# A change to a kernel

A Trainium2 kernel in raw Bass. Each change is traced through the code before it is run; then its result is given, and at the end why.

## The inputs

From the reference program:

~~~python
D_MODEL = 1024
BATCH = 1
SEQ = 256
DEPTH = 1
CHUNK = 64
D_POOL = D_MODEL // 2
POOL_WINDOWS = (2, 4, 8, 16)
POOL_GROUPS = len(POOL_WINDOWS)
POOL_GROUP_DIM = D_POOL // POOL_GROUPS
D_CONV = D_MODEL // 2
CONV_WIDTH = 3
D_IN = D_POOL + 3 * D_CONV + 2 * D_MODEL
N_KEYS = 128
N_EXPERTS = N_KEYS * N_KEYS
PEER_HEADS = 8
PEER_QUERY_DIM = 256
PEER_HALF = PEER_QUERY_DIM // 2
PEER_TOPK = 16
PEER_TOKEN_BLOCK = 128
RMS_EPS = 1e-6
A_HEADS = 8
A_HEAD_DIM = 128
IDX_HEADS = 8
IDX_DIM = 64
TOPK_MAX = 256
Q_BLOCK = 128
REL_BUCKETS = 32
REL_MAX_DIST = 128
B_HEADS = 8
B_HEAD_DIM = D_MODEL // B_HEADS
B_CHUNK = 64
C_HEADS = 4
C_QK_DIM = 256
C_V_DIM = 512
C_CHUNK = 128
N_GROUPS = 4
EXPERTS_PER_GROUP = 8
N_EXPERTS_2 = N_GROUPS * EXPERTS_PER_GROUP
EXPERT_TOPK = 2
D_EXPERT = 512
EPS = 1e-6
A_WIDTH = A_HEADS * A_HEAD_DIM
B_WIDTH = B_HEADS * B_HEAD_DIM
C_QK_WIDTH = C_HEADS * C_QK_DIM
C_V_WIDTH = C_HEADS * C_V_DIM
N_IN = sum(IN_SPLITS)
_drawn_inputs = setup_inputs
def setup_inputs(seed=0):
    out = dict(first_inputs(seed))
    for name, value in second_inputs(seed + 1).items():
        if name != "x":
            out[name + "_2"] = value
    return out
def setup_inputs(seed=0):
    import zlib
    import numpy as np
    out = dict(_drawn_inputs(seed))
    spreads = {}
    factors = {'pool_scale': 2.871,
     'rel_bias_2': 2.79,
     'norm2_g_2': 3.129,
     'hgrn_norm_g_2': 8.0,
     'router_group_b_2': 8.0,
     'router_expert_b_2': 8.0}
    for name, (base, spread) in spreads.items():
        noise = np.random.default_rng([zlib.crc32(name.encode()), seed]).standard_normal(out[name].shape)
        drawn = base * np.exp(spread * noise) if base else spread * noise
        out[name] = jnp.asarray(drawn.astype(out[name].dtype))
    for name, factor in factors.items():
        out[name] = (out[name] * factor).astype(out[name].dtype)
    return out
~~~

## The kernel

This version passes the check below. Parts that the changes do not touch are left out, as marked.

~~~python
from contextlib import ExitStack
import numpy as np
import concourse.bass as bass
from concourse import mybir
F32 = mybir.dt.float32
F32R = mybir.dt.float32r
U32 = mybir.dt.uint32
I32 = mybir.dt.int32
ALU = mybir.AluOpType
ACT = mybir.ActivationFunctionType
AX = mybir.AxisListType
P = 128
RING = 6
HALF = 2048
PARTS = 4
# ... lines 16 to 24 left out
class Queue:
# ... lines 26 to 28 left out
    def wait(self, *tokens):
        for t in tokens:
# ... lines 31 to 36 left out
            if self.met.get(sem.name, 0) < value:
                self.met[sem.name] = value
                self.ops.append(lambda e, s=sem, v=value: e.wait_ge(s, v))
    def last(self):
        return (self.sem, self.count) if self.count else None
    def do(self, fn, *tokens):
        if self.linked:
            self.wait(self.last())
        self.wait(*tokens)
        self.count += 1
        self.ops.append(lambda e: fn(e).then_inc(self.sem, 1))
        return (self.sem, self.count)
    def plain(self, fn, *tokens):
        self.wait(*tokens)
        self.ops.append(fn)
    def dma(self, group, fn, *tokens):
        self.wait(*tokens)
        group.count += 16
        self.ops.append(lambda e: fn(e).then_inc(group.sem, 16))
# ... lines 56 to 59 left out
class Chunk:
    def __init__(self, n, src, sems):
        self.n, self.src, self.slot = n, src, n % RING
        self.tok = (sems[n % RING], 16 * (n // RING + 1))
        self.done = None
class Bank:
    def __init__(self, ap):
        self.ap, self.free = ap, None
class Part:
    def __init__(self, chunk, view, eng):
        self.chunk, self.view, self.eng = chunk, view, eng
class Splitter:
    def __init__(self, T, A, chunk, bufs):
        self.T, self.A, self.chunk, self.bufs = T, A, chunk, bufs
        self.free = [None] * len(bufs)
        self.parts, self.taken, self.made = [], 0, 0
    def expect(self, srcs, engines, cut):
        for src in srcs:
            c = self.chunk(src)
            c.done = []
# ... lines 80 to 85 stand in the diff
    def ahead(self, n):
        while self.made < min(n, len(self.parts)):
            self.split(self.made)
            self.made += 1
    def take(self):
        n = self.taken
        self.taken += 1
        self.ahead(n + PARTS)
        return self.parts[n]
    def split(self, n):
# ... lines 96 to 102 stand in the diff
                         self.free[i])
        p.chunk.done += [a, p.tok]
    def give(self, p, token):
        self.free[self.parts.index(p) % PARTS] = token
def free_dims(ap, *dims):
    return bass.AP(tensor=ap.tensor, offset=ap.offset, ap=[list(ap.ap[0])] + [list(d) for d in dims])
def build(nc, a, out):
    ctx = ExitStack()
    with ctx:
# ... lines 112 to 117 left out
        grow = [sb(f"g{i}", 1024) for i in range(4)]
        cid = sb("cid", 144)
        st = sb("st", 64)
        banks = [Bank(ctx.enter_context(nc.psum_tensor(f"ps{i}", [P, 512], F32))[:, :]) for i in range(8)]
        mod_d = nc.dram_tensor("mod_scratch", [6, 1024], F32, kind="Internal").ap()
        rr_d = nc.dram_tensor("rr_scratch", [8, 512], F32, kind="Internal").ap()
        ring_sems = [sem(f"s_ring{i}") for i in range(RING)]
        V = Queue(sem("s_dve"), True)
        A = Queue(sem("s_act"), True)
        G = Queue(sem("s_pool"), True)
        T = Queue(sem("s_pe"), False)
# ... lines 129 to 131 left out
        def chunk(src):
            c = Chunk(len(chunks), src, ring_sems)
            chunks.append(c)
            c.ap = ring[c.slot][:, :]
            return c
        def halves(src):
            return [src[:, 0:HALF], src[:, HALF:2 * HALF]]
        def pair(src, n):
            return [src[2 * n], src[2 * n + 1]]
        usable = list(range(8))
        turn = [0]
        def bank():
            b = banks[usable[turn[0] % len(usable)]]
            turn[0] += 1
            return b
        scopes = [ExitStack()]
        names = [0]
        def ar(n, dt=F32):
            names[0] += 1
            return scopes[-1].enter_context(nc.sbuf_tensor(f"t{names[0]}", [P, n], dt))[:, :]
        def inner():
            scopes.append(ExitStack())
        def leave():
            scopes.pop().close()
        def barrier():
            toks = [q.last() for q in (T, A, V, G)]
            for q in (T, A, V, G):
                q.wait(*toks)
            return toks
        def split_bufs():
            return [(ar(1024, F32R), ar(1024, F32R)) for _ in range(PARTS)]
        def r3(ap, n):
            return ap.rearrange("p (a b) -> p a b", a=n)
        def mm(o, l, r, start, stop):
            return lambda e: e.matmul(o, l, r, start=start, stop=stop)
# ... lines 167 to 174 left out
        t_x0 = row_load(A, g_x, 0, a["g_mix"][0, :])
# ... lines 176 to 178 left out
        pgw = ar(512)
        invc = ar(1024)
        pcs = ar(4)
# ... lines 182 to 192 left out
        def rmsnorm(src, g, dst, junk, cols, *toks, tiles=(0, 1)):
            first, end = tiles[0], tiles[-1] + 1
            ss, (ms, sq, r, t) = st[:, 0:2], (st[:, 2 * i + first:2 * i + end] for i in range(1, 5))
            for tt in tiles:
                s = A.do(lambda e, tt=tt: e.activation(junk, src[:, tt, :], ACT.Square,
                                                       accum_out=ss[:, tt:tt + 1]), *toks)
            m = V.do(lambda e: e.tensor_scalar(ms, ss[:, first:end], 1.0 / cols, 1e-6, ALU.mult, ALU.add), s)
            s = A.do(lambda e: e.activation(sq, ms, ACT.Sqrt), m)
            inv_sqrt(r, sq, ms, t, s)
            for tt in tiles:
                k = V.do(lambda e, tt=tt: e.scalar_tensor_tensor(
                    out=dst[:, tt, :], in0=src[:, tt, :], scalar=st[:, 6 + tt:7 + tt], in1=g,
                    op0=ALU.mult, op1=ALU.mult), *toks)
            return k
# ... lines 207 to 216 left out
        def transposes(src, dst, nk, *toks):
            got = []
# ... lines 219 to 233 left out
        def transposes_split(src, hi, lo, nk, *toks):
            got = []
            for kp in range(nk // 2):
                b = bank()
                for kk in range(2):
                    for tt in range(2):
                        o = b.ap[:, kk * 256 + tt * 128:kk * 256 + tt * 128 + 128]
                        i = src[:, tt, (2 * kp + kk) * 128:(2 * kp + kk + 1) * 128]
                        f = (lambda e, o=o, i=i: e.transpose(o, i, ident))
                        if kk and tt:
                            t = T.do(f, *toks)
                        else:
                            T.plain(f, b.free, *toks)
                h, l, ps = hi[:, 2 * kp:2 * kp + 2, :], lo[:, 2 * kp:2 * kp + 2, :], r3(b.ap, 2)
                k = A.do(lambda e, h=h, ps=ps: e.activation(h, ps, ACT.Copy), t)
                b.free = V.do(lambda e, h=h, l=l, ps=ps: e.tensor_tensor(l, ps, h.bitcast(F32), ALU.subtract), k)
                got.append(b.free)
            return got[-1]
        def proj_t(sp, rhs, evac, *toks):
            xh, xl = rhs
            for half in range(2):
                b = bank()
                for j in range(2):
                    p = sp.take()
                    o = b.ap[:, j * 256:j * 256 + 256]
                    for k in range(8):
                        T.plain(mm(o, p.lo[:, k, :], xh[:, k, :], k == 0, False), p.tok, b.free, *toks)
                    for k in range(8):
                        T.plain(mm(o, p.hi[:, k, :], xl[:, k, :], False, False))
                    for k in range(8):
                        f = mm(o, p.hi[:, k, :], xh[:, k, :], False, k == 7)
# ... lines 265 to 268 left out
                    sp.give(p, t)
                    if j == 1:
                        b.free = evac(half, b.ap, t)
                    yield
        def proj_n(sp, lhs, evac, *toks):
            xh, xl = lhs
            bs = [bank(), bank()]
            for q in range(4):
                p = sp.take()
                ts = []
                for tt in range(2):
                    rows = slice(tt * 128, tt * 128 + 128)
                    for kk in range(2):
                        k, w = 2 * q + kk, slice(kk * 512, kk * 512 + 512)
                        T.plain(mm(bs[tt].ap, xh[:, k, rows], p.hi[:, w], k == 0, False), p.tok, bs[tt].free, *toks)
                        T.plain(mm(bs[tt].ap, xl[:, k, rows], p.hi[:, w], False, False))
                        f = mm(bs[tt].ap, xh[:, k, rows], p.lo[:, w], False, k == 7)
                        if kk == 1:
                            ts.append(T.do(f))
                        else:
                            T.plain(f)
                sp.give(p, ts[1])
                if q == 3:
                    for tt in range(2):
                        bs[tt].free = evac(tt, bs[tt].ap, ts[tt])
                yield
        def go(gen, beside=lambda: None):
            for _ in gen:
                beside()
        hT = (r3(ar(2048, F32R), 8), r3(ar(2048, F32R), 8))
        hN_f = ar(2048)
        hN = r3(hN_f, 2)
# ... lines 301 to 307 stand in the diff
        sp = Splitter(T, A, chunk, split_bufs())
        msum = [ar(512) for _ in range(2)]
        modr = [ar(512) for _ in range(2)]
        c_ada = []
        def ada_chunks(n):
            return [chunk(src) for src in halves(a["ada_w_2"][n])]
        c_ada = []
# ... lines 315 to 330 stand in the diff
        t_om = [None, None]
        def modulation(first, c_ada, msum, modr, adab, *toks):
            t_am = [None, None]
            ended = []
            def summed(n, i):
                b = bank()
                T.plain(mm(b.ap[0:1, :], one, msum[i], True, False), c_ada[n - first][1].done, b.free, t_ones)
                t_am[i] = T.do(mm(b.ap[0:1, :], ident[0:12, n:n + 1], adab[0:12, :], False, True), *toks)
                return b
            def stored(n, i, b):
                b.free = A.do(lambda e: e.activation(modr[i][0:1, :], b.ap[0:1, :], ACT.Copy), t_am[i], t_om[i])
                t_om[i] = A.dma(g_md[i], lambda e: e.dma_start(
                    mod_d[n // 2:n // 2 + 1, n % 2 * 512:n % 2 * 512 + 512], modr[i][0:1, :]), b.free)
            for n, cs_ in enumerate(c_ada, first):
                i = n % 2
                for k in range(8):
                    c = cs_[k // 4]
                    w = r3(c.ap, 4)[:, k % 4, :]
                    if k == 0:
                        V.do(lambda e, i=i, w=w: e.tensor_scalar(msum[i], w, csg[:, 0:1], None, ALU.mult),
                             c.tok, t_cs, t_am[i], *toks)
                    else:
                        c.done = V.do(lambda e, i=i, w=w, k=k: e.scalar_tensor_tensor(
                            out=msum[i], in0=w, scalar=csg[:, k:k + 1], in1=msum[i], op0=ALU.mult, op1=ALU.add), c.tok)
                    if n > first and k == 3:
                        ended.append(summed(n - 1, 1 - i))
                    if n > first and k == 6:
# ... lines 358 to 365 left out
        def pour(n=2):
            for _ in range(n):
                next(ada, None)
        pre = {}
        for name, dst, off in (("p", pp[0], 16), ("c", cu, 2), ("b", zb, 0), ("v", zv, 0)):
            def evac(half, ps, t, dst=dst, off=off, name=name):
                k = copy_out(1, dst[:, 2 * half:2 * half + 2, off:off + 256], r3(ps, 2), t)
                pre.setdefault(name, []).append(k)
                return k
            go(proj_t(sp, hT, evac, ht), pour)
        for lv in range(4):
            d = 1 << lv
            lo = 2 * d - 1
            V.do(lambda e, lv=lv, d=d, lo=lo: e.tensor_tensor(
                pp[lv + 1][:, :, lo:272], pp[lv][:, lv > 0:, lo:272], pp[lv][:, lv > 0:, lo - d:272 - d], ALU.add),
                pre["p"], z1)
# ... lines 382 to 403 stand in the diff
            for k in (1, 2):
# ... lines 405 to 411 stand in the diff
            def make():
                for n in range(2):
                    def evac(half, ps, t, n=n):
                        k = A.do(lambda e: e.activation(dst[:, 4 * n + 2 * half:4 * n + 2 * half + 2, :], r3(ps, 2),
                                                        ACT.Sigmoid), t, free)
                        got.append(k)
# ... lines 418 to 452 stand in the diff
            for n in range(2):
                b = bank()
                for k in range(8):
                    c = c_wo[n][k // 4]
                    f = mm(b.ap, mT[:, k, tt * 128:tt * 128 + 128], r3(c.ap, 4)[:, k % 4, :], k == 0, k == 7)
                    T.wait(c.tok, b.free, t_m)
                    if k % 4 == 3:
                        c.done = t = T.do(f)
                    else:
                        T.plain(f)
                xs = x[:, tt, n * 512:n * 512 + 512]
                b.free = V.do(lambda e, b=b, xs=xs: e.tensor_tensor(xs, xs, b.ap, ALU.add), t)
            t_h2 = rmsnorm(x, grow[1][:, :], r3(hold, 2), pf_f, 1024, V.last(), tiles=(tt,))
# ... lines 466 to 470 left out
        hN = r3(hold, 2)
# ... lines 472 to 475 left out
        S = S_f.rearrange("p (t h k) -> p t h k", t=2, h=16)
# ... lines 477 to 487 left out
        ab = [ar(256) for _ in range(2)]
# ... lines 489 to 492 left out
        hT = (r3(ar(2048, F32R), 8), r3(ar(2048, F32R), 8))
        rb, ohb, rrs = ar(8), ar(512), ar(512)
        sp = Splitter(T, A, chunk, split_bufs())
        sk_f = ar(2048)
        for n in range(4):
            sp.expect(pair(a["w_q"], n), [G], "cols")
# ... lines 499 to 504 left out
        ht = transposes_split(hN, hT[0], hT[1], 8, t_h2)
# ... lines 506 to 510 left out
        def picks(tt, q):
            o, first = tt * 256 + 64 * q, tt * 128 + 32 * q
            fr = slice(first, first + 32)
# ... lines 514 to 549 left out
        def softmax(tt, q):
            first = tt * 128 + 32 * q
# ... lines 552 to 595 left out
        b.free = t_bt = A.do(lambda e, b=b: e.activation(rrs[0:8, :], b.ap[0:8, :], ACT.Copy), t)
# ... lines 597 to 624 left out
        got = {}
# ... lines 626 to 641 left out
        def add_picks(tt):
            for n in range(2):
                xs, b = x[:, tt, n * 512:n * 512 + 512], sums[tt][n]
                b.free = V.do(lambda e, b=b, xs=xs: e.tensor_tensor(xs, xs, b.ap, ALU.add), t_sum[tt])
        sums = [[bank(), bank()] for _ in range(2)]
        free = {bk: bk.free for bks in sums for bk in bks}
# ... lines 648 to 654 left out
        for c0 in range(0, 256, 2):
# ... lines 656 to 663 left out
            k = V.do(lambda e, c0=c0: e.tensor_tensor(wts[:, c0:c0 + 2], wts[:, c0:c0 + 2], act[:, c0:c0 + 2], ALU.mult),
                     got["act", c0])
            for col in range(c0, c0 + 2):
                s, i, tt = got[col][0], col % 4, col // 128
                d = A.do(lambda e, i=i, col=col: e.activation(diag[i], ident, ACT.Copy, scale=wts[:, col:col + 1]),
# ... lines 669 to 672 left out
            if c0 % 128 == 126:
                t_sum[c0 // 128] = T.last()
# ... lines 675 to 683 left out
        hT = (r3(ar(2048, F32R), 8), r3(ar(2048, F32R), 8))
        mT = r3(ar(2048), 8)
        sg = r3(hold, 8)
        rel = ar(512)
        tmp = r3(rel, 2)
        sp = Splitter(T, A, chunk, split_bufs())
        def run_t(dst, n, toks_out, fn=ACT.Copy):
            def evac(half, ps, t):
                d = dst[:, 4 * n + 2 * half:4 * n + 2 * half + 2, :]
                k = A.do(lambda e: e.activation(d, r3(ps, 2), fn), t)
                toks_out.append(k)
                return k
            return proj_t(sp, hT, evac, ht)
        def run_n(dst, n, toks_out):
            def evac(tt, ps, t):
                d = dst[:, tt, n * 512:n * 512 + 512]
                k = A.do(lambda e: e.activation(d, ps, ACT.Copy), t)
                toks_out.append(k)
                return k
            return proj_n(sp, hT, evac, ht)
        def run_silu(dst, toks_out, free, fix=None):
            def evac(tt, ps, t):
                d = dst[tt]
                k = A.do(lambda e: e.activation(d, ps, ACT.Sigmoid), t, free)
                k = V.do(lambda e: e.tensor_tensor(d, d, ps, ALU.mult), k)
                k2 = V.do(lambda e: e.tensor_tensor(r3(d, 4), r3(d, 4), fix, ALU.mult)) if fix is not None else k
                toks_out.append(k2)
                return k
            return proj_n(sp, hT, evac, ht)
        def wire(names):
            raw = {}
            for name in names:
                kind, src = name[0], name[1]
                if kind == "t":
# ... lines 718 to 723 stand in the diff
        GV, GG = [G, V], [G]
        wa, wb, wc = a["w_branch_a_2"], a["w_branch_b_2"], a["w_branch_c_2"]
        def t_(eng, *ns):
            return [("t", pair(w2, n), eng) for n in ns]
        def n_(eng, *ns):
            return [("n", pair(w2, n), eng) for n in ns]
        raw = wire(t_([V], 4) + t_(GG, 0, 1, 2, 3) + n_(GG, 5, 6) + t_(GG, 27) + t_(GV, 28)
                   + [("raw", [wa[n] for n in range(4)], "a")]
# ... lines 732 to 750 stand in the diff
        aq, ak = r3(aq_f, 8), r3(ak_f, 8)
        iq = r3(ar(1024), 4)
        ikE, ikO = ar(256), ar(256)
        iw = r3(ar(16), 2)
        bias = [r3(ar(8 * 128), 8), r3(ar(8 * 256), 8)]
        Ls = [ar(8 * 128), ar(8 * 256)]
        sc = [ar(128), ar(256)]
        sc2 = [ar(128), ar(256)]
# ... lines 759 to 767 left out
        ht = transposes_split(r3(hold, 2), hT[0], hT[1], 8, t_hold)
        z1 = G.do(lambda e: e.memset(ikE, 0.0))
        z2 = G.do(lambda e: e.memset(ikO, 0.0))
        g_rev = group("rev")
        t_aq, t_av, t_iq, t_oa = [], [], [], []
# ... lines 773 to 779 left out
        k = A.do(lambda e: e.activation(wsh, wsm, ACT.Copy), t_ga)
        t_ws = V.do(lambda e: e.tensor_tensor(wsl, wsm, wsh.bitcast(F32), ALU.subtract), k)
        go(run_t(aq, 0, t_aq))
        w3h, w3l = r3(wsh, 8), r3(wsl, 8)
        b = bank()
        for k in range(8):
            o = b.ap[:, 0:256]
            T.plain(mm(o, w3h[:, k, 0:128], hT[0][:, k, :], k == 0, False), t_ws, b.free)
            T.plain(mm(o, w3h[:, k, 0:128], hT[1][:, k, :], False, False))
            f = mm(o, w3l[:, k, 0:128], hT[0][:, k, :], False, k == 7)
# ... lines 790 to 793 left out
        A.do(lambda e, b=b: e.activation(ikE[0:64, :], b.ap[0:64, 0:256], ACT.Copy), t, z1)
        b.free = t_ik = A.do(lambda e, b=b: e.activation(ikO[64:128, :], b.ap[64:128, 0:256], ACT.Copy), t, z2)
        b = bank()
        iwT = sc2[1][0:8, :]
        for k in range(8):
            o = b.ap[0:8, 0:256]
            T.plain(mm(o, w3h[:, k, 128:136], hT[0][:, k, :], k == 0, False), b.free)
            T.plain(mm(o, w3h[:, k, 128:136], hT[1][:, k, :], False, False))
            f = mm(o, w3l[:, k, 128:136], hT[0][:, k, :], False, k == 7)
# ... lines 803 to 806 left out
        b.free = t = A.do(lambda e, b=b: e.activation(iwT, b.ap[0:8, 0:256], ACT.Copy, scale=IDX_SCALE), t)
        b = bank()
        T.plain(mm(b.ap[:, 0:8], iwT[:, 0:128], ident[0:8, 0:8], True, True), b.free, t)
        t = T.do(mm(b.ap[:, 8:16], iwT[:, 128:256], ident[0:8, 0:8], True, True))
        b.free = t_iw = V.do(lambda e, b=b: e.tensor_copy(iw, r3(b.ap[:, 0:16], 2)), t)
# ... lines 812 to 851 left out
        for tt in range(2):
            hs = 4 >> tt
            for hq in range(8 // hs):
                b = bank()
                bs = bias[tt][:, hq * hs:hq * hs + hs, :]
# ... lines 857 to 863 left out
        for tt in range(2):
            n = 128 * (tt + 1)
            qs = slice(tt * 128, tt * 128 + 128)
            L3 = r3(Ls[tt], 8)
            for hp in range(4):
                b = bank()
# ... lines 870 to 883 left out
            t_L = V.do(lambda e, L3=L3, n=n, tt=tt: e.tensor_tensor(
                L3, L3, free_dims(mx[:, 24 * tt:24 * tt + 8], [1, 8], [0, n]), ALU.subtract))
        t_lg = T.last()
        t_sm = {}
        t_sg, make_a = gates(sp, sg, None, ht)
# ... lines 889 to 899 left out
        oaT = r3(ak_f, 8)
        for tt in range(2):
            L3 = r3(Ls[tt], 8)
            t_pt = []
            for s in range(tt + 1):
                for hq in range(2):
                    b = bank()
# ... lines 907 to 914 left out
                    t_pt.append(b.free)
            for hq in range(2):
                b = bank()
                for j in range(4):
                    h = 4 * hq + j
                    for s in range(tt + 1):
                        f = mm(b.ap[:, j * 128:j * 128 + 128], av[:, s, h * 128:h * 128 + 128], PT[tt][s][:, h, :],
                               s == 0, s == tt)
                        if j == 3 and s == tt:
                            t = T.do(f)
                        else:
# ... lines 926 to 932 stand in the diff
        bq, bk, bb, E, Gt = (ar(2048) for _ in range(5))
        bl = Gt
        bi, bg = r3(ar(2048), 2), r3(ar(2048), 2)
        acc = ar(2048)
        accx = E[:, 0:1024]
        masks = ar(8 * 128).bitcast(I32)
        lbt = ar(40)
# ... lines 940 to 949 left out
        G.do(lambda e, E=E: e.memset(E, 1.0))
        t_rm = G.do(lambda e, E=E: e.memset(free_dims(E, [64, 32]), 0.0))
        t_az = G.do(lambda e, acc=acc: e.memset(acc, 0.0))
        V.do(lambda e: e.tensor_tensor(lbt[:, 8:16], lbt[:, 0:8], lbt[:, 0:8], ALU.subtract), t_gb)
        k = A.do(lambda e: e.activation(lbt[:, 16:24], lbt[:, 8:16], ACT.Exp), V.last())
        V.do(lambda e: e.reciprocal(lbt[:, 24:32], lbt[:, 16:24]), k)
        V.do(lambda e: e.tensor_tensor(lbt[:, 24:32], lbt[:, 24:32], lbt[:, 16:24], ALU.mult))
        V.do(lambda e: e.tensor_tensor(lbt[:, 24:32], lbt[:, 24:32], lbt[:, 24:32], ALU.subtract))
# ... lines 958 to 961 left out
        V.do(lambda e, bk=bk: e.tensor_tensor(b3(bk), b3(bk), om_b, ALU.mult), t_bf)
        V.do(lambda e, bk=bk: e.tensor_tensor(b3(bk), b3(bk), lb_b, ALU.add))
        t_f = V.do(lambda e, bl=bl, bk=bk: e.tensor_scalar(bl, bk, 2.0 ** -63, None, ALU.max))
        V.do(lambda e, bk=bk: e.tensor_scalar(bk, bk, -1.0, 1.0, ALU.mult, ALU.add))
# ... lines 966 to 968 left out
        t_b = V.do(lambda e, bb=bb, E=E, bl=bl: e.tensor_tensor_scan(bb, E, bl, 0.0, ALU.mult, ALU.add), k, t_rm)
        go(run_t(b3(bq), 1, t_bq))
        G3, acc3 = b3(Gt), r3(acc, 16)
        t_sg, make_b = gates(sp, sg, t_m, ht)
# ... lines 973 to 979 left out
        def fill(n):
            for _ in range(n):
# ... lines 982 to 986 left out
        def products(hf, lhs, rhs, *toks):
            bs = []
            for q in range(2 * hf, 2 * hf + 2):
                b = bank()
                for j in range(4):
                    h, half = (4 * q + j) // 2, j % 2
# ... lines 993 to 1043 left out
        V.do(lambda e: e.tensor_tensor(E4[:, :, 0, :], free_dims(bls[:, 0:8], [1, 8], [0, 64]), B4[:, :, 0, :], ALU.subtract), A.last())
        V.do(lambda e: e.tensor_tensor(E4[:, :, 1, :], v8(lastc(1)), B4[:, :, 1, :], ALU.subtract))
# ... lines 1046 to 1050 left out
        V.do(lambda e, E=E, Gt=Gt, bk=bk: e.tensor_tensor(hv(Gt, 0), hv(E, 0), hv(bk, 0), ALU.mult), k, t_mm)
# ... lines 1052 to 1054 left out
        for q in range(2):
            b = bank()
# ... lines 1057 to 1064 left out
            t_ax.append(b.free)
        oN = r3(bq, 2)
        sqj = bk
        t_fin = [T.last(), V.last()]
        bg_f = bg.rearrange("p a b -> p (a b)")
        k = A.do(lambda e, Gt=Gt: e.activation(Gt, bg_f, ACT.Sigmoid), t_fin, t_bg)
        V.do(lambda e, Gt=Gt: e.tensor_tensor(bg_f, bg_f, Gt, ALU.mult), k)
        V.do(lambda e: e.tensor_tensor(r3(bg_f, 16), r3(bg_f, 16), free_dims(hg, [0, 16], [1, 128]), ALU.mult), t_gb)
        t_on = []
        for tt in range(2):
            for q in range(2):
                b = bank()
                for j in range(4):
                    h = 4 * q + j
                    o = b.ap[:, j * 128:j * 128 + 128]
                    v = slice(h * 128, h * 128 + 128)
# ... lines 1081 to 1088 left out
                t_on.append(b.free)
        V.do(lambda e, sqj=sqj, bq=bq: e.tensor_tensor(sqj, bq, bq, ALU.mult), t_on)
        h_ss, h_ms, h_sq, h_r, h_t = (sst[:, 16 * i:16 * i + 16] for i in range(5))
        V.do(lambda e, sqj=sqj: e.tensor_reduce(h_ss, r3(sqj, 16), AX.X, ALU.add))
        t_e = V.do(lambda e: e.tensor_scalar(h_ms, h_ss, 1.0 / 128, 1e-6, ALU.mult, ALU.add))
        for _ in filler:
            pass
        k = A.do(lambda e: e.activation(h_sq, h_ms, ACT.Sqrt), t_e)
        inv_sqrt(h_r, h_sq, h_ms, h_t, k)
        V.do(lambda e, bq=bq: e.tensor_tensor(r3(bq, 16), r3(bq, 16), free_dims(h_r, [1, 16], [0, 128]), ALU.mult))
# ... lines 1099 to 1105 stand in the diff
        cq, ck_ = ar(2048), ar(2048)
        ocT = r3(ar(16 * 256), 16)
        rt1, rt2 = ar(1024), ar(1024)
        at0, at1 = r3(ar(1024), 4), r3(ar(512), 4)
        cv = [r3(ar(1024), 2) for _ in range(2)]
        cg = [r3(ar(1024), 2) for _ in range(2)]
        oc = [r3(rt1, 2), r3(rt2, 2)]
        tab = ar(1536)
# ... lines 1114 to 1122 left out
        for src in (cq, ck_):
# ... lines 1124 to 1131 left out
            V.do(lambda e, s0=s0: e.tensor_tensor(s0, u0, s0, ALU.subtract))
            V.do(lambda e, s1=s1: e.tensor_tensor(s1, s1, cosb, ALU.mult))
            t_rot.append(V.do(lambda e, s1=s1: e.tensor_tensor(s1, s1, u1, ALU.add)))
# ... lines 1135 to 1137 left out
        t_oc = []
        turned = None
        t_cv, t_cg = {}, {}
        def values(h):
            i = h % 2
            t_cv[h], t_cg[h] = [], []
            def evac_v(tt, ps, t):
                k = A.do(lambda e, o=cv[i][:, tt, :]: e.activation(o, ps, ACT.Copy), t, cv_free[i])
                t_cv[h].append(k)
                return k
            go(proj_n(sp, hT, evac_v))
            go(run_silu([cg[i][:, tt, :] for tt in range(2)], t_cg[h], cg_free[i]))
        values(0)
        for h in range(4):
            b = bank()
# ... lines 1153 to 1164 left out
            t_at.append(b.free)
        for h in range(4):
# ... lines 1167 to 1169 left out
            bs = []
            for tt in range(2):
                b = bank()
# ... lines 1173 to 1177 left out
                k = A.do(lambda e, b=b, tt=tt: e.activation(sjunk, b.ap[:, :], ACT.Square,
                                                            accum_out=cst_[:, tt:tt + 1]), t, V.last())
                bs.append(b)
            cv_free[i] = t
            ms, sq, r_, t_ = (cst_[:, 8 * q:8 * q + 2] for q in range(1, 5))
            k = V.do(lambda e, ms=ms: e.tensor_scalar(ms, cst_[:, 0:2], 1.0 / 512, 1e-6, ALU.mult, ALU.add), k)
            k = A.do(lambda e, ms=ms, sq=sq: e.activation(sq, ms, ACT.Sqrt), k)
            inv_sqrt(r_, sq, ms, t_, k)
            for tt in range(2):
                bs[tt].free = k = V.do(lambda e, tt=tt, i=i, b=bs[tt], r_=r_: e.scalar_tensor_tensor(
                    out=oc[i][:, tt, :], in0=b.ap[:, :], scalar=r_[:, tt:tt + 1], in1=cg[i][:, tt, :],
                    op0=ALU.mult, op1=ALU.mult), oc_free[i], t_cg[h])
            cg_free[i] = k
            t_oc += transposes(oc[i], ocT[:, 4 * h:4 * h + 4, :], 4, k)
# ... lines 1192 to 1198 stand in the diff
                b = bank()
                for k in range(8):
                    c = raw["o"][2 * n + k // 4]
                    f = mm(b.ap, mT[:, k, tt * 128:tt * 128 + 128], r3(c.ap, 4)[:, k % 4, :], k == 0, k == 7)
                    T.wait(c.tok, b.free, t_m)
                    if k % 4 == 3:
                        c.done = t = T.do(f)
                    else:
                        T.plain(f)
                xs = x[:, tt, n * 512:n * 512 + 512]
                b.free = V.do(lambda e, b=b, n=n: e.tensor_tensor(
                    rel, b.ap, grow[0][:, n * 512:n * 512 + 512], ALU.mult), t, t_gt1)
                V.do(lambda e, xs=xs: e.tensor_tensor(xs, xs, rel, ALU.add))
            rmsnorm(x, grow[1][:, :], hN, rt1, 1024, V.last(), tiles=(tt,))
            t_hn = V.do(lambda e, tt=tt: e.tensor_tensor(hN[:, tt, :], hN[:, tt, :], grow[2][:, :], ALU.add), t_sh)
        t_g2 = row_load(A, g_r[0], 0, mod_d[5, :], V.last())
        leave()
        toks = barrier()
        leave()
        inner()
        hT = r3(ar(2048), 8)
# ... lines 1220 to 1233 left out
        sgb = [ar(512) for _ in range(2)]
        hge = [ar(512) for _ in range(2)]
        hgT = [(r3(ar(512, F32R), 4), r3(ar(512, F32R), 4)) for _ in range(2)]
        bufs = split_bufs()
        yg = [ar(1024) for _ in range(2)]
# ... lines 1239 to 1245 left out
        ht = transposes(hN, hT, 8, t_hn)
        def weights(T, A, chunk, engines, at_first):
            sp = Splitter(T, A, chunk, bufs)
            for src, ex in ([("eg", 0), ("eu", 0)] + [(src, ex + (src != "ed")) for ex in range(32)
                                                      for src in ("eg", "eu", "ed") if ex + (src != "ed") < 32]):
                sp.expect(halves(a[src][ex]), engines if sp.parts else at_first, "rows")
            sp.ahead(PARTS)
            return sp
        sp = weights(T, A, chunk, [V], [G])
        b = bank()
# ... lines 1256 to 1264 left out
        b.free = V.do(lambda e, b=b: e.tensor_tensor(lg3, r3(b.ap[:, 0:72], 2), free_dims(rbb, [0, 2], [1, 36]), ALU.add), t, t_go)
# ... lines 1266 to 1287 left out
        V.do(lambda e, b=b: e.tensor_scalar(pos[:, 0:8], b.ap[:, 0:8], 1.0, None, ALU.add), t)
        V.do(lambda e: e.tensor_tensor(pos[:, 0:8], pos[:, 0:8], sc4[:, 16:24], ALU.mult))
        V.do(lambda e: e.tensor_scalar(pos[:, 0:8], pos[:, 0:8], -1.0, None, ALU.add))
        b.free = V.do(lambda e, b=b: e.tensor_reduce(cnt[:, 0:1], b.ap[:, 8:12], AX.X, ALU.max))
# ... lines 1292 to 1330 left out
        def experts(T, V, A, sp, first):
            done = {}
# ... lines 1333 to 1377 left out
            def up(ex, between):
                g = ex // 8
                hb, sb_ = hge[ex % 2], sgb[ex % 2]
                got = []
# ... lines 1382 to 1416 left out
                b.free = done["hT", ex] = V.do(lambda e, b=b: e.tensor_tensor(
                    hl, r3(b.ap, 4), hh.bitcast(F32), ALU.subtract), k, done.get(("d", ex - 2)))
# ... lines 1419 to 1442 left out
            def back(g):
                for tt in range(2):
                    for n in range(2):
# ... lines 1446 to 1449 left out
                        xs = x[:, tt, n * 512:n * 512 + 512]
# ... lines 1451 to 1465 left out
        for p in range(1, 256 // CAP):
# ... lines 1467 to 1470 left out
            sems2 = [sem(f"s_ring{i}_{p}") for i in range(RING)]
# ... lines 1472 to 1483 left out
            for q in (T2, V2, A2):
                q.wait(T2.last(), V2.last(), A2.last())
# ... lines 1486 to 1504 left out
        def load(e, cs, before):
            for c in cs:
                if c.n >= RING:
                    done = cs[c.n - RING].done
# ... lines 1509 to 1513 left out
                e.dma_start(c.ap, c.src).then_inc(c.tok[0], 16)
        @block.sync
        def _(e):
# ... lines 1517 to 1522 left out
        def _(e):
            run(e, T.ops)
        @block.vector
        def _(e):
            run(e, V.ops)
        @block.scalar
        def _(e):
            run(e, A.ops)
        @block.gpsimd
        def _(e):
            run(e, G.ops)
def constants():
# ... lines 1535 to 1540 left out
    c[:, C_COS:C_COS + 256] = np.cos(ang)
    c[:, C_SIN:C_SIN + 256] = np.sin(ang)
    s, t = np.arange(128)[:, None], np.arange(256)[None, :]
    for h in range(4):
        g = np.log(1.0 - 2.0 ** (-5.0 - h))
        d = np.where(t >= s, np.exp((t - s) * g), 0.0) * (256.0 ** -0.5)
        c[:, C_DEC + h * 256:C_DEC + h * 256 + 256] = d
    for g, w in enumerate((2, 4, 8, 16)):
        c[:, C_INV + g * 256:C_INV + g * 256 + 256] = 1.0 / np.minimum(np.arange(256) + 1, w)
    rel = np.maximum(255 - np.arange(512), 0)
    relf = np.maximum(rel, 1).astype(np.float32)
    large = 16 + (np.log(relf / np.float32(16)) / np.float32(np.log(8.0)) * np.float32(16)).astype(np.int32)
    bucket = np.where(rel < 16, rel, np.minimum(large, 31))
    c[bucket, C_OH + np.arange(512)] = 1.0
    c[:, C_OH + 512:C_OH + 640] = np.eye(128)[::-1]
    c[:, C_MOE:C_MOE + 128] = np.arange(128)
    c[:, C_MOE + 128:C_MOE + 256] = np.triu(np.ones((128, 128)), 1)
    c[:, C_MOE + 256:C_MOE + 384] = 1.0
    m = np.zeros((P, 8, 128), np.int32)
    s, t = np.arange(128)[:, None], np.arange(128)[None, :]
# ... lines 1561 to 1564 left out
    return c, m.reshape(P, 1024)
def kernel(**inputs):
    import concourse.bacc as bacc
    from concourse.bass_utils import run_bass_kernel_spmd
    i = {k: np.asarray(v) for k, v in inputs.items()}
    def cols(w, cw=512):
        k, n = w.shape
        return w.reshape(k // 128, 128, n // cw, cw).transpose(2, 1, 0, 3).reshape(n // cw, 128, -1)
    def rows(w):
        k, n = w.shape
        return w.reshape(k // 128, 128, n).transpose(1, 0, 2).reshape(128, -1)
    w2 = i["w_in_2"][0]
    offs = np.cumsum([0, 1024, 1024, 1024, 512, 64, 8] + [1024] * 4 + [1024, 1024, 2048, 2048] + [1024] * 3)
    aq, ak, av, iq, ik, iw, bq, bf, bi, bg, cq, ck, cv, cg, ga, gb, gc = (
        w2[:, offs[n]:offs[n + 1]] for n in range(17))
    pairs = lambda w: w.reshape(1024, 4, 128, 2).transpose(0, 1, 3, 2).reshape(1024, 1024)
    big = np.concatenate([aq, ak, iq, av, bq, bf, bi, bg, pairs(cq), pairs(ck), cv, cg, ga, gb, gc], axis=1)
    big = np.concatenate([
        cols(big[:, n * 512:n * 512 + 512], 256) if n not in (5, 6, 11, 12, 13, 14, *range(19, 27))
        else rows(big[:, n * 512:n * 512 + 512]).reshape(128, 2, 2048).transpose(1, 0, 2) for n in range(33)])
    wc = i["w_branch_c_2"][0]
    cst, masks = constants()
    arrays = {
        "x": i["x"], "cst": cst, "masks": masks,
        "g_mix": i["g_mix"], "g_ffn": i["g_ffn"], "g_final": i["g_final"],
        "w_in": cols(i["w_in"][0], 256),
        "pgw": i["pool_group_w"][0].transpose(1, 0, 2).reshape(128, 512),
        "pcs": i["pool_scale"][0].reshape(4, 128).T,
        "cvw": i["conv_w"][0].reshape(3, 4, 128).transpose(2, 0, 1).reshape(128, 12),
        "wbp": cols(i["w_branch_pool"][0]), "wbc": cols(i["w_branch_conv"][0]),
        "w_out": cols(i["w_out"][0]), "w_q": cols(i["w_q"][0], 256),
        "skT": i["sub_keys"][0].transpose(3, 0, 1, 2).reshape(128, 2048),
        "expert_uv": np.concatenate([i["expert_u"][0], i["expert_v"][0]], axis=1),
        "c_2": i["c_2"].reshape(8, 128).T, "ada_w_2": cols(i["ada_w_2"][0]), "ada_b_2": i["ada_b_2"],
        "norm1_g_2": i["norm1_g_2"], "norm2_g_2": i["norm2_g_2"], "final_norm_g_2": i["final_norm_g_2"],
        "w_in_2": big, "w_small": rows(np.concatenate([ik, ik, iw], axis=1)),
# ... lines 1601 to 1607 stand in the diff
        "eg": i["expert_w_gate_2"][0].reshape(32, 8, 128, 512).transpose(0, 2, 1, 3).reshape(32, 128, 4096),
        "eu": i["expert_w_up_2"][0].reshape(32, 8, 128, 512).transpose(0, 2, 1, 3).reshape(32, 128, 4096),
        "ed": i["expert_w_down_2"][0].reshape(32, 4, 128, 1024).transpose(0, 2, 1, 3).reshape(32, 128, 4096),
    }
    nc = bacc.Bacc("TRN2", target_bir_lowering=False, num_devices=1)
    feed, aps = {}, {}
    for name, v in arrays.items():
        feed["in_" + name] = np.ascontiguousarray(v)
        aps[name] = nc.dram_tensor("in_" + name, v.shape, mybir.dt.from_np(v.dtype), kind="ExternalInput").ap()
    out = nc.dram_tensor("out_0", (1, 256, 1024), F32, kind="ExternalOutput").ap()
# ... lines 1618 to 1620 left out
~~~

## The check

Each version is built for the chip and then run in the instruction-level simulator with its race detector on. The run must end, and the outputs must be finite and agree with the reference within bounds. A version can fail by a data race, a semaphore race, a deadlock, NaN or inf, wrong values, a read of memory that it has not written, or a refusal by the build. The simulator fills memory that was never written with NaN and refuses most reads of bytes that still belong to an earlier tile.

## Change 1, to the kernel above

~~~diff
--- before.py
+++ after.py
@@ -80,6 +80,8 @@
             for q in range(2):
                 if cut == "cols":
                     v = c.ap.rearrange("p (k n) -> p k n", k=8)[:, :, q * 128:q * 128 + 128]
+                elif cut == "wide":
+                    v = c.ap.rearrange("p (k n) -> p k n", k=4)[:, :, q * 256:q * 256 + 256]
                 else:
                     v = c.ap[:, q * 1024:q * 1024 + 1024]
                 self.parts.append(Part(c, v, engines[len(self.parts) % len(engines)]))
@@ -96,7 +98,7 @@
         p, i = self.parts[n], n % PARTS
         hi, lo = self.bufs[i]
         if p.view.ndim == 3:
-            hi, lo = (t.rearrange("p (k n) -> p k n", k=8) for t in (hi, lo))
+            hi, lo = (t.rearrange("p (k n) -> p k n", k=p.view.shape[1]) for t in (hi, lo))
         p.hi, p.lo = hi, lo
         a = self.A.do(lambda e: e.activation(hi, p.view, ACT.Copy), p.chunk.tok, self.free[i])
         p.tok = p.eng.do(lambda e: e.tensor_tensor(lo, p.view, hi.bitcast(F32), ALU.subtract), a, p.chunk.tok,
@@ -301,7 +303,8 @@
         pf_f = ar(1024)
         pp = [r3(ar(n * 272), n) for n in (4, 4, 3, 2, 1)]
         cu = r3(ar(4 * 258), 4)
-        zb, zv, aT, bT = (r3(ar(1024), 4) for _ in range(4))
+        zb, zv = (r3(ar(1024), 4) for _ in range(2))
+        abT = tuple(r3(ar(1024, F32R), 4) for _ in range(2))
         pf, cy = r3(pf_f, 4), zv
         mT = r3(ar(2048), 8)
         tmp = r3(ar(512), 2)
@@ -315,16 +318,18 @@
         for n in range(6):
             sp.expect(pair(a["w_in"], n), [G, V], "cols")
             c_ada.append(ada_chunks(n))
-        c_wbp = [chunk(a["wbp"][n]) for n in range(2)]
+        sp.expect(pair(a["wbp"], 0), [G, V], "wide")
         for n in range(6, 8):
             sp.expect(pair(a["w_in"], n), [G, V], "cols")
             c_ada.append(ada_chunks(n))
-        c_wbc = [chunk(a["wbc"][n]) for n in range(2)]
+        sp.expect(pair(a["wbc"], 0), [G, V], "wide")
         c_wo = [[chunk(src) for src in halves(a["w_out"][n])] for n in range(2)]
         t_ones = G.do(lambda e: e.memset(one, 1.0))
         z1 = G.do(lambda e: e.memset(pp[0][:, :, 0:16], 0.0))
         z2 = G.do(lambda e: e.memset(cu[:, :, 0:2], 0.0))
-        ht = transposes_split(hN, hT[0], hT[1], 8, rmsnorm(x, grow[0][:, :], hN, pf_f, 1024, t_x0))
+        k = rmsnorm(x, grow[0][:, :], hN, pf_f, 1024, t_x0)
+        sp.ahead(PARTS)
+        ht = transposes_split(hN, hT[0], hT[1], 8, k)
         k = A.do(lambda e: e.activation(csg, cs, ACT.Sigmoid), c_tok)
         t_cs = V.do(lambda e: e.tensor_tensor(csg, csg, cs, ALU.mult), k)
         g_md = [group(f"mod{i}") for i in range(2)]
@@ -382,22 +387,6 @@
             V.do(lambda e, lv=lv: e.tensor_tensor(pf[:, lv, :], pp[lv + 1][:, 0, 16:272],
                                                   invc[:, lv * 256:lv * 256 + 256], ALU.mult))
         t_pf = V.do(lambda e: e.tensor_tensor(pf, pf, pp[0][:, :, 16:272], ALU.subtract))
-        t_a = []
-        for half in range(2):
-            b = bank()
-            for j in range(2):
-                g = 2 * half + j
-                f = mm(b.ap[:, j * 256:j * 256 + 256], pgw[:, g * 128:g * 128 + 128], pf[:, g, :], True, True)
-                if j:
-                    t = T.do(f)
-                else:
-                    T.plain(f, t_pf, b.free)
-            for j in range(2):
-                g = 2 * half + j
-                k = A.do(lambda e, g=g, j=j, b=b: e.activation(aT[:, g, :], b.ap[:, j * 256:j * 256 + 256],
-                                                               ACT.Copy, scale=pcs[:, g:g + 1]), t)
-            b.free = k
-            t_a.append(k)
         V.do(lambda e: e.tensor_tensor(cu[:, :, 2:258], cu[:, :, 2:258], zv, ALU.mult), pre["c"], pre["v"], z2)
         for g in range(4):
             V.do(lambda e, g=g: e.tensor_scalar(cy[:, g, :], cu[:, g, 0:256], cvw[:, g:g + 1], None, ALU.mult))
@@ -405,7 +394,7 @@
                 V.do(lambda e, g=g, k=k: e.scalar_tensor_tensor(
                     out=cy[:, g, :], in0=cu[:, g, k:k + 256], scalar=cvw[:, 4 * k + g:4 * k + g + 1],
                     in1=cy[:, g, :], op0=ALU.mult, op1=ALU.add))
-        t_b = V.do(lambda e: e.tensor_tensor(bT, cy, zb, ALU.mult), pre["b"])
+        t_b = V.do(lambda e: e.tensor_tensor(cy, cy, zb, ALU.mult), pre["b"])
         sg = r3(hN_f, 8)
         def gates(sp, dst, free, *toks):
             got = []
@@ -418,35 +407,60 @@
                         return k
                     yield from proj_t(sp, hT, evac, *toks)
             return got, make()
-        def branch(c, tmp, kts, blks, sgs, tsg, m0, first, *toks):
-            m_ = mT[:, m0:m0 + 2, :]
-            b = bank()
-            for j, blk in enumerate(blks):
-                for n, (l, r) in enumerate(kts(blk)):
-                    f = mm(b.ap[:, j * 256:j * 256 + 256], l, r, n == 0, n == len(kts(blk)) - 1)
-                    if j == 1 and n == len(kts(blk)) - 1:
+        def pooled():
+            got = []
+            for half in range(2):
+                b = bank()
+                for j in range(2):
+                    g = 2 * half + j
+                    f = mm(b.ap[:, j * 256:j * 256 + 256], pgw[:, g * 128:g * 128 + 128], pf[:, g, :], True, True)
+                    if j:
                         t = T.do(f)
                     else:
-                        T.plain(f, c, b.free, *toks)
+                        T.plain(f, t_pf, b.free)
+                for j in range(2):
+                    g = 2 * half + j
+                    ps, sc = b.ap[:, j * 256:j * 256 + 256], pcs[:, g:g + 1]
+                    k = A.do(lambda e, g=g, ps=ps, sc=sc: e.activation(abT[0][:, g, :], ps, ACT.Copy, scale=sc), t)
+                    b.free = V.do(lambda e, g=g, ps=ps, sc=sc: e.scalar_tensor_tensor(
+                        out=abT[1][:, g, :], in0=ps, scalar=sc, in1=abT[0][:, g, :].bitcast(F32),
+                        op0=ALU.mult, op1=ALU.subtract), k)
+                    got.append(b.free)
+            return got
+        def conved(*toks):
+            k = A.do(lambda e: e.activation(abT[0], cy, ACT.Copy), *toks)
+            return [V.do(lambda e: e.tensor_tensor(abT[1], cy, abT[0].bitcast(F32), ALU.subtract), k)]
+        def block_pair(p, b, xs, first, last, *toks):
+            xh, xl = xs
+            terms = [(p.lo, xh), (p.hi, xl), (p.hi, xh)]
+            for j in range(2):
+                o, cs_ = b.ap[:, j * 256:j * 256 + 256], slice(j * 128, j * 128 + 128)
+                for i, (w, y) in enumerate(terms):
+                    for k in range(4):
+                        f = mm(o, w[:, k, cs_], y[:, k, :], first and i == 0 and k == 0, last and i == 2 and k == 3)
+                        if j == 1 and i == 2 and k == 3:
+                            t = T.do(f)
+                        else:
+                            T.plain(f, p.tok, b.free if first else None, *toks)
+            return t
+        def gated(b, t, m0, sgs, tsg, first):
+            m_ = mT[:, m0:m0 + 2, :]
             if first:
-                k = V.do(lambda e: e.tensor_tensor(m_, sgs, r3(b.ap[:, :], 2), ALU.mult), t, tsg)
-                b.free = k
+                b.free = k = V.do(lambda e: e.tensor_tensor(m_, sgs, r3(b.ap, 2), ALU.mult), t, tsg)
             else:
-                b.free = V.do(lambda e: e.tensor_tensor(tmp, sgs, r3(b.ap[:, :], 2), ALU.mult), t, tsg)
+                b.free = V.do(lambda e: e.tensor_tensor(tmp, sgs, r3(b.ap, 2), ALU.mult), t, tsg)
                 k = V.do(lambda e: e.tensor_tensor(m_, m_, tmp, ALU.add))
-            return t, k
+            return k
         t_m = None
-        for br, (c, rhs, toks) in enumerate(((c_wbp, aT, t_a), (c_wbc, bT, t_b))):
+        for br in range(2):
             t_sg, make = gates(sp, sg, t_m)
             go(make, pour)
+            toks = conved(T.last(), t_b) if br else pooled()
             for q in range(4):
-                w = r3(c[q // 2].ap, 4)
-                t, t_m = branch(c[q // 2].tok, tmp,
-                                lambda blk, w=w, rhs=rhs: [(w[:, k, blk * 128:blk * 128 + 128], rhs[:, k, :])
-                                                           for k in range(4)],
-                                (q % 2 * 2, q % 2 * 2 + 1), sg[:, 2 * q:2 * q + 2, :], t_sg[q],
-                                2 * q, br == 0, toks)
-                c[q // 2].done = t
+                b, p = bank(), sp.take()
+                t = block_pair(p, b, abT, True, True, toks)
+                sp.give(p, t)
+                t_m = gated(b, t, 2 * q, sg[:, 2 * q:2 * q + 2, :], t_sg[q], br == 0)
                 if br:
                     pour(1)
         for tt in range(2):
@@ -718,6 +732,8 @@
                     sp.expect(src, name[2], "cols")
                 elif kind == "n":
                     sp.expect(src, name[2], "rows")
+                elif kind == "w":
+                    sp.expect(src, name[2], "wide")
                 else:
                     raw.setdefault(name[2], []).extend(chunk(v) for v in src)
             return raw
@@ -732,19 +748,20 @@
                    + t_(GV, 9, 10, 7, 8) + n_(GV, 11, 12) + n_(GG, 13, 14) + t_(GG, 29, 30)
                    + [("raw", [wb[n] for n in range(4)], "b")]
                    + t_(GV, 15, 16, 17, 18) + n_(GV, 19, 23, 20, 24, 21, 25, 22, 26) + t_(GV, 31, 32)
-                   + [("raw", [wc[n] for n in range(8)], "c")]
+                   + [("w", pair(wc, n), GV) for n in range(4)]
                    + [("raw", halves(a["w_out_2"][n]), "o") for n in range(2)])
-        def merge(cks, oT, nk, first, toks, t_sg):
-            for u in range(4):
-                cs_ = cks[u * (nk // 8):(u + 1) * (nk // 8)]
-                ws_ = [r3(c.ap, 8) for c in cs_]
-                t, k = branch([c.tok for c in cs_], tmp,
-                              lambda blk: [(ws_[kk // 8][:, kk % 8, blk * 128:blk * 128 + 128], oT[:, kk, :])
-                                           for kk in range(nk)],
-                              (0, 1), sg[:, 2 * u:2 * u + 2, :], t_sg[u], 2 * u, first, toks)
-                for c in cs_:
-                    c.done = t
-            return k
+        def merge(cks, oT, first, toks, t_sg):
+            for u, c in enumerate(cks):
+                b, w = bank(), r3(c.ap, 8)
+                for j in range(2):
+                    for k in range(8):
+                        f = mm(b.ap[:, j * 256:j * 256 + 256], w[:, k, j * 128:j * 128 + 128], oT[:, k, :], k == 0, k == 7)
+                        if j == 1 and k == 7:
+                            c.done = t = T.do(f)
+                        else:
+                            T.plain(f, c.tok, b.free, *toks)
+                t = gated(b, t, 2 * u, sg[:, 2 * u:2 * u + 2, :], t_sg[u], first)
+            return t
         inner()
         toks = [T.last(), A.last(), V.last(), G.last()]
         aq_f, ak_f = ar(2048), ar(2048)
@@ -926,7 +943,7 @@
                             T.plain(f, b.free, t_pt, t_av)
                 b.free = copy_out(hq, oaT[:, 4 * hq:4 * hq + 4, tt * 128:tt * 128 + 128], r3(b.ap[:, :], 4), t, t_lg)
                 t_oa.append(b.free)
-        t_m = merge(raw["a"], oaT, 8, True, t_oa, t_sg)
+        t_m = merge(raw["a"], oaT, True, t_oa, t_sg)
         toks = barrier()
         leave()
         inner()
@@ -1099,7 +1116,7 @@
         k = V.do(lambda e, oN=oN, bg=bg: e.tensor_tensor(oN, oN, bg, ALU.mult), t_bg)
         obT = b3(bb)
         t_ob = transposes(oN, obT, 8, k)
-        t_m = merge(raw["b"], obT, 8, False, t_ob, t_sg)
+        t_m = merge(raw["b"], obT, False, t_ob, t_sg)
         toks = barrier()
         leave()
         inner()
@@ -1192,7 +1209,26 @@
             oc_free[i] = T.last()
         t_sg, make_c = gates(sp, sg, t_m, ht)
         go(make_c)
-        t_m = merge(raw["c"], ocT, 16, False, t_oc, t_sg)
+        bs = [bank() for _ in range(4)]
+        t_hT = [T.last()] * 2
+        t_sp = {}
+        def parted(kq):
+            i, v = kq % 2, ocT[:, 4 * kq:4 * kq + 4, :]
+            hi, lo = (t[:, 4 * i:4 * i + 4, :] for t in hT)
+            k = A.do(lambda e: e.activation(hi, v, ACT.Copy), t_oc, t_hT[i])
+            t_sp[kq] = V.do(lambda e: e.tensor_tensor(lo, v, hi.bitcast(F32), ALU.subtract), k)
+            return hi, lo
+        xs = [parted(0), parted(1)]
+        for kq in range(4):
+            for q in range(4):
+                p = sp.take()
+                t = block_pair(p, bs[q], xs[kq % 2], kq == 0, kq == 3, t_sp[kq])
+                sp.give(p, t)
+                if kq == 3:
+                    t_m = gated(bs[q], t, 2 * q, sg[:, 2 * q:2 * q + 2, :], t_sg[q], False)
+            t_hT[kq % 2] = t
+            if kq < 2:
+                xs[kq] = parted(kq + 2)
         hN = r3(hold, 2)
         for tt in range(2):
             for n in range(2):
@@ -1601,7 +1637,7 @@
         "rel_bias_2": i["rel_bias_2"],
         "hgrn_lb_raw_2": i["hgrn_lb_raw_2"].reshape(8, 128).T, "hgrn_norm_g_2": i["hgrn_norm_g_2"],
         "w_branch_a_2": cols(i["w_branch_a_2"][0], 256), "w_branch_b_2": cols(i["w_branch_b_2"][0], 256),
-        "w_branch_c_2": np.stack([cols(wc[0:1024], 256), cols(wc[1024:2048], 256)], axis=1).reshape(8, 128, 2048),
+        "w_branch_c_2": np.concatenate([cols(wc[n * 512:n * 512 + 512]) for n in range(4)]),
         "w_out_2": cols(i["w_out_2"][0]),
         "rw": rows(np.concatenate([i["router_group_w_2"][0], i["router_expert_w_2"][0]], axis=1)),
         "rb": np.concatenate([i["router_group_b_2"], i["router_expert_b_2"]], axis=1),
~~~

### Trace

1. The hunks in order.
   - Splitter: adds a "wide" view (k=4, 256 columns); buffer views take k from `p.view.shape[1]`.
   - Tiles: `aT, bT` (F32, 1024 each) become `abT`, two F32R tiles of 1024.
   - Chunk list: `wbp`, `wbc` go through the splitter as 4 parts each; `sp.ahead(PARTS)` is added before the transposes.
   - The pool matmuls leave the straight line and become `pooled()`; `bT` becomes `cy` in place.
   - `branch` is replaced by `pooled`, `conved`, `block_pair`, `gated`; the two-branch loop is rewritten.
   - `wire` gains kind "w"; branch c weights become 16 wide parts; `merge` drops `nk`.
   - The two `merge` calls for a and b follow.
   - Branch c: four PSUM banks held over four K quarters, with `hT` reused for split halves of `ocT`.
   - Host: `w_branch_c_2` is regrouped as four blocks of 512 rows.

2. Wide view. A `wbp` chunk is [128, 2048], k=4 by 512. q=0 gives columns 0..255, q=1 gives 256..511, each [128,4,256] = 1024 elements, the size of a split buffer. `p.view.shape[1]` is 8 for "cols" and 4 for "wide". Two chunks give parts for output blocks (0,1), (2,3), (4,5), (6,7), matching `2 * q` in `gated`. The layout closes.

3. Space. `abT` is two tiles of 4096 bytes, as `aT` and `bT` were; phase 2 allocates nothing new. No growth.

4. Ring order: can the earlier splits stall? Counting chunks from w_in 5: w5 at 0,1; ada5 2,3; wbp 4,5; w6 6,7; ada6 8,9; w7 10,11; ada7 12,13; wbc 14,15; w_out from 16.
   - Part 24 (wbp) is split when part 20 is taken; position 4 needs ada4 (position -2) finished. Twenty yields with `pour` of 2 give 40 steps, five matrices at eight k steps each, if the left-out yield stands per k. That is ada0..4.
   - Part 36 (wbc, position 14) is split at take 32 and needs ada6. The 8 steps poured beside w6 supply it.
   - w_out at 16..19 needs w7 and ada7; the w7 pours supply them.
   As far as the printed lines show, no cycle.

5. `pooled()`. `T.plain(f, t_pf, b.free)` then `T.do(f)`; A copies with scale into `abT[0]`, V subtracts into `abT[1]`. The V op has PSUM in0, SBUF in1 and a `pcs` scalar: one PSUM tensor, legal. `b.free` is the last V token, after both A reads. `block_pair` receives `got`, all V tokens, each after its A token, so both halves are written before T reads them.
   Do A and V meet in a bank? For half 0, V on g=0 waits only on A of g=0 and V's last, and A on g=1 waits only on `t` and A's last. Both are ready together and read columns 0..255 and 256..511 of one bank. The Trainium skill's PSUM page says two different engines on one bank and quadrant collide, reads against reads included. This is a real hazard on the chip. Whether the simulator flags a read-read pair is not settled by the printed lines. It stays open as a possible earlier report.

6. `conved(T.last(), t_b)`. A overwrites `abT[0]` only after the last branch-0 matmul, as T.last postdates it and the skill states that matmuls complete in program order. V's write to `abT[1]` waits on that A op. `cy` is written by V with `t_b` passed. Closes.

7. `gated` and its names. The removed `branch` took `tmp` as a parameter; `gated(b, t, m0, sgs, tsg, first)` does not. Its lambda is `V.do(lambda e: e.tensor_tensor(tmp, sgs, r3(b.ap, 2), ALU.mult), ...)`. Which `tmp` does it write? `do` only appends `lambda e: fn(e).then_inc(...)`; the body is called by `run(e, V.ops)` in the block at the end. `tmp` is a variable of `build`, first `r3(ar(512), 2)`, later rebound by `tmp = r3(rel, 2)`. So the branch-1 calls in phase 1 emit writes to the phase 2 tile `rel`, not to the phase 1 `tmp`. `m_`, `sgs` and `b` are locals of the call and are safe; `mT` is sliced at call time.
   What lives at that address in phase 1? Base offsets depend on left-out lines. If both phases start at one base, `rel` lies after 16 KiB of `hT` and 8 KiB of `mT`, near 24 KiB; phase 1 has about 8 KiB, then 16 KiB of `hT`, then `hN_f` (which is `sg`) from near 24 KiB. That would overwrite gate values. The exact victim is not certain. The write to a foreign tile is.

8. `block_pair` in branches 1 and 2 of the first model. `first` and `last` are both True: for j=0 twelve matmuls, start on the first and stop on the twelfth; then j=1 does the same. The j=0 group is finished before the j=1 start, so clearing its bits is harmless. F32R meets F32R throughout. Closes.

9. `merge` for a and b. Four chunks, each k=8 by 256, two blocks; j=0 is complete before j=1 starts. `c.done = t` is set on the last matmul. `tmp` is `rel` here at run time, the intended tile. Closes.

10. Branch c data. `ocT[:, 4*kq:4*kq+4]` is 512 rows, matching the host's `wc[n * 512:n * 512 + 512]` and `pair(wc, n)`. `parted` writes `hT[:, 4*i:4*i+4, :]` after `t_hT[i]`: T.last after `make_c` for the first two, the last matmul of quarter kq afterwards. Its lambdas hold locals. The split for part n+3 waits on `free` of part n-1, already given. Ordering closes.

11. Branch c accumulation. `block_pair(p, bs[q], xs[kq % 2], kq == 0, kq == 3, ...)`; start is `first and i == 0 and k == 0`, inside the loop over j.
    - kq=0, j=0: start at columns 0..255, twelve products, no stop.
    - kq=0, j=1: start again, at columns 256..511 of the same bank, all 128 partitions.
    Does the second start touch the open group? The PSUM page says `first_mm` clears the written bits of the whole 2 KiB bank on the quadrants written, leaving the data. Columns 0..255 now hold the quarter-0 sum with clear bits.
    - kq=1, j=0: `mm(o, p.lo...)` with start False finds clear bits and overwrites. The quarter-0 sum is lost; the following products set and add.
    - kq=1, j=1: its bits are still set, so it adds properly.
    - kq=3: j=0 holds quarters 1 to 3, j=1 holds all four.
    This repeats for q = 0..3, so blocks 0, 2, 4, 6 of the branch miss head 0's contribution. Nothing refills it before `gated` adds into `mT`.

12. Weighing. Step 11 is certain on every schedule: half of the output blocks of branch c lose a quarter of their sum, finite, with no error raised. Step 7 also puts a phase 1 product into the wrong tile and may corrupt gates. Both point to finite wrong outputs, carried through `w_out_2` and the expert routing. The read-read bank meeting of step 5 comes earlier in the run but may go unreported. The forecast is wrong values, with a bank conflict as the main alternative.

Verdict before the run: it gives wrong values (chance of passing: 3 in 100).

### Result

The version failed with a data race.

~~~text
PsumBankConflict: PSUM bank conflict (core 0): Activation READ(ps5) and the earlier DVE READ(ps5) both use PSUM bank 5, partitions 0-31, and nothing orders them: the earlier instruction is DVE instruction #98 and engine Activation is only synchronized with DVE instructions through #88.
Prior Instruction I-14723 : DVE TensorScalarPtr wait:S[s_act]>=53 out=[dt.float32r@t20_set:[[1024, 128], [1, 256]]] in=[dt.float32@ps5_set:[[512, 128], [1, 256]], dt.float32@t4_set:[[4, 128], [1, 1]], dt.float32@t19_set:[[1024, 128], [1, 256]]] op0=AluOpType.mult reverse0=False op1=AluOpType.subtract reverse1=False apply_transpose=False is_tensor_scalar_addr=False is_scalar_tensor_tensor=True is_tensor_tensor_scan=False negate_second_output=False  update:S[s_dve]++1
Current Instruction I-22320 : ACT Activation wait:S[s_act]>=53 out=[dt.float32r@t19_set+256:[[1024, 128], [1, 256]]] in=[dt.float32@ps5_set+256:[[512, 128], [1, 256]], 0, dt.float32@t4_set+1:[[4, 128], [1, 1]], 0] func=ActivationFunctionType.Copy  update:S[s_act]++1
~~~

## Trying a fix

Step 5 found the message's fault: in `pooled()`, DVE instruction #98 reads ps5 columns 0 to 255, ACT reads ps5+256, and both wait only for s_act>=53. The patch also mends step 7's late `tmp` and step 11's second start, which this stop hides.

~~~diff
--- before.py
+++ after.py
@@ -423,4 +423,7 @@
                     ps, sc = b.ap[:, j * 256:j * 256 + 256], pcs[:, g:g + 1]
                     k = A.do(lambda e, g=g, ps=ps, sc=sc: e.activation(abT[0][:, g, :], ps, ACT.Copy, scale=sc), t)
+                for j in range(2):
+                    g = 2 * half + j
+                    ps, sc = b.ap[:, j * 256:j * 256 + 256], pcs[:, g:g + 1]
                     b.free = V.do(lambda e, g=g, ps=ps, sc=sc: e.scalar_tensor_tensor(
                         out=abT[1][:, g, :], in0=ps, scalar=sc, in1=abT[0][:, g, :].bitcast(F32),
@@ -438,5 +441,5 @@
                 for i, (w, y) in enumerate(terms):
                     for k in range(4):
-                        f = mm(o, w[:, k, cs_], y[:, k, :], first and i == 0 and k == 0, last and i == 2 and k == 3)
+                        f = mm(o, w[:, k, cs_], y[:, k, :], first and i == j == k == 0, last and i == 2 and k == 3)
                         if j == 1 and i == 2 and k == 3:
                             t = T.do(f)
@@ -449,6 +452,6 @@
                 b.free = k = V.do(lambda e: e.tensor_tensor(m_, sgs, r3(b.ap, 2), ALU.mult), t, tsg)
             else:
-                b.free = V.do(lambda e: e.tensor_tensor(tmp, sgs, r3(b.ap, 2), ALU.mult), t, tsg)
-                k = V.do(lambda e: e.tensor_tensor(m_, m_, tmp, ALU.add))
+                b.free = V.do(lambda e, tmp=tmp: e.tensor_tensor(tmp, sgs, r3(b.ap, 2), ALU.mult), t, tsg)
+                k = V.do(lambda e, tmp=tmp: e.tensor_tensor(m_, m_, tmp, ALU.add))
             return k
         t_m = None
~~~

Both DVE reads of a bank now wait for its second ACT copy, and the next half uses another bank. Binding `tmp` at the call keeps each phase on its own tile. With one start per bank, the first product at j=1 finds clear bits and overwrites, and later quarters add to both halves. No tile or bank is added. The main risks are a simulator objection to a block without its own start and a ring stall that rests on left-out lines. Chance of passing: 77 in 100.

The patched version stopped with an error in the simulator.

~~~text
RuntimeError: I-3221: start=False matmul into ps7 outside an open accumulation group in that PSUM bank (none started, already stopped, or the data belongs to another group): missing start=True?
~~~

### A second try, on top of the first

The first bank conflict is not reported again, but the first patch fell short in `block_pair`. The message says that I-3221, a start=False matmul into ps7, falls outside an open accumulation group of its bank. In the first model both flags are True: at j=0 the start is raised at i=0, k=0, and the stop at i=2, k=3, after twelve products. The first product at j=1 now has no start, because the first patch asked for `i == j == k == 0`, so it meets a stopped group. The instruction is likely the first such product. In branch c the same would happen at kq=3. The stop belongs only on the bank's last product, at j=1, i=2, k=3. A second start would be wrong there, since it clears the open sum's bits.

~~~diff
--- before.py
+++ after.py
@@ -441,5 +441,6 @@
                 for i, (w, y) in enumerate(terms):
                     for k in range(4):
-                        f = mm(o, w[:, k, cs_], y[:, k, :], first and i == j == k == 0, last and i == 2 and k == 3)
+                        f = mm(o, w[:, k, cs_], y[:, k, :], first and i == j == k == 0,
+                               last and j == 1 and i == 2 and k == 3)
                         if j == 1 and i == 2 and k == 3:
                             t = T.do(f)
~~~

Each bank now has one group: 24 products in the first model, 96 over four quarters in branch c, with one start and one stop. At j=1 the bits are clear, so its first product overwrites, and all later ones add. The reads follow the stop. The patch adds no wait and no space. What remains is a fault later in the run that was never reached, such as a ring stall or wrong values. Chance of passing: 84 in 100.

The patched version passed the check.

The run confirms that the patched version passes in the simulator; it was not run on a chip. The fault is cured by order: each DVE read in `pooled()` now follows both ACT reads of its bank. That gives up the overlap of the `j` = 0 subtraction with the second copy. Binding `tmp` and using a single start per bank were not tested alone, so neither is proven. The last patch only removed the stop at `j` = 0; that meets the simulator's rule on open groups and cures nothing that a chip would meet.

## Why change 1 failed

The message and the Trainium skill's PSUM page agree on the rule: ScalarE and VectorE accesses to one bank and quadrant must be ordered, even if both read and their columns differ. Before the change only ACT emptied the pool matmuls' banks. A chip would be harmed if the reads overlapped: the page measured that pair raising `PSUM_COLLISION` and mostly returning wrong data.

Change 1 gave each half its own start and stop; the first patch removed the second start and left both stops. The simulator accepts one of this kernel's matmuls without a start only while its bank has an open group, so here two column halves sharing one start must also share one stop, on the last product of the second half. On the chip the page measured no effect of the stop flag: there the single start matters, since it clears the whole bank's bits, and the other half's first product then overwrites.

The trace in hindsight. Step 5 found exactly the reported pair, then left it open: "Whether the simulator flags a read-read pair is not settled by the printed lines." Step 12 followed with "may go unreported" and forecast wrong values. That assumed a checker laxer than the chip. The check runs a race detector, and the page cited in that step counts reads against reads. The missing order needs no particular timing, and `pooled()` is issued before any `gated` call and before branch c, so it ranks first.

Step 4 is off by one: `take` calls `self.ahead(n + PARTS)`, so taking part n splits up to part n+3, and parts 24 and 36 are split when parts 21 and 33 are taken, not 20 and 32. Each split comes one yield later than it says, so its conclusion stands.

The patched version has neither other fault. For step 7, `tmp=tmp` binds the tile at the call. For step 11, one start per bank leaves the open sum's bits alone. Neither failure was reached in a run. Step 12 expected step 11 to pass with "no error raised"; the first try's message names data that "belongs to another group", so the simulator might have stopped there instead of giving wrong values.

To carry over. When two engines use one PSUM bank, as an ACT and DVE pair per column block does, check that every access of one engine to a 32-partition quadrant of that bank is ordered against every access of the other to the same quadrant; disjoint columns and read-only access do not excuse it. When column blocks of one bank share a start and their matmuls are issued as `mm` issues them, with only `start` and `stop` given, the simulator needs them to share one stop as well, on the last matmul issued among them.
